# A change to a kernel

A Trainium2 kernel in raw Bass. Each change is traced through the code before it is run; then its result is given, and at the end why.

## The inputs

From the reference program:

~~~python
D_MODEL = 1024
BATCH = 1
SEQ = 256
DEPTH = 1
DEC_BATCH = 8
DEC_SEQ = 1
PAST_LEN = 2048
PAGE_SIZE = 128
N_META = 16
DN_HEADS = 4
DN_DK = 128
DN_DV = 128
DN_QK_W = DN_HEADS * DN_DK
DN_V_W = DN_HEADS * DN_DV
DN_CONV = 4
DN_CHUNK = 64
RW_HEADS = 8
RW_N = 64
RW_W = RW_HEADS * RW_N
RW_W_RANK = 64
RW_A_RANK = 64
RW_G_RANK = 128
PEER_HEADS = 8
PEER_NKEYS = 128
PEER_N = PEER_NKEYS * PEER_NKEYS
PEER_QDIM = 256
PEER_HALF = PEER_QDIM // 2
PEER_TOPK = 16
PEER_BLOCK = 256
NORM_EPS = 1e-6
GN_EPS = 64e-5
N_QKV = 2 * DN_QK_W + DN_V_W
O_Z = N_QKV
O_BETA = O_Z + DN_V_W
O_ALPHA = O_BETA + DN_HEADS
O_RW = O_ALPHA + DN_HEADS
N_RW = 3 * RW_W + RW_W_RANK + RW_A_RANK + RW_G_RANK
O_GATE = O_RW + N_RW
N_IN = O_GATE + 2 * D_MODEL
kernel_name = 'hybrid_deltanet_rwkv7_peer_meta_step'
~~~

The reference program's inputs, by name, type and shape:

~~~text
x_prompt: float32 [1, 256, 1024]
x_sample: float32 [8, 1, 1024]
cache_dn_conv: float32 [1, 8, 3, 1536]
state_dn: float32 [1, 8, 4, 128, 128]
cache_rw_shift: float32 [1, 8, 1, 1792]
state_rw: float32 [1, 8, 8, 64, 64]
meta_tokens: float32 [16, 1024]
ln1: float32 [1, 1024]
w_in: float32 [1, 1024, 5896]
dn_conv_w: float32 [1, 4, 1536]
dn_a_log: float32 [1, 4]
dn_dt_bias: float32 [1, 4]
dn_norm_w: float32 [1, 128]
rw_mu: float32 [1, 1792]
rw_w0: float32 [1, 512]
rw_w2: float32 [1, 64, 512]
rw_a0: float32 [1, 512]
rw_a2: float32 [1, 64, 512]
rw_g2: float32 [1, 128, 512]
rw_k_k: float32 [1, 512]
rw_k_a: float32 [1, 512]
rw_r_k: float32 [1, 8, 64]
rw_gn_w: float32 [1, 512]
rw_gn_b: float32 [1, 512]
w_up_dn: float32 [1, 512, 1024]
w_up_rw: float32 [1, 512, 1024]
w_out: float32 [1, 1024, 1024]
ln2: float32 [1, 1024]
peer_wq: float32 [1, 1024, 2048]
peer_keys: float32 [1, 8, 2, 128, 128]
peer_u: float32 [1, 16384, 1024]
peer_v: float32 [1, 16384, 1024]
ln_f: float32 [1024]
~~~

## The kernel

This version passes the check below. Parts that the changes do not touch are left out, as marked.

~~~python
from contextlib import ExitStack
import concourse.bass as bass
from concourse import mybir
F32 = mybir.dt.float32
U32 = mybir.dt.uint32
ALU = mybir.AluOpType
ACT = mybir.ActivationFunctionType
AX = mybir.AxisListType.X
D = 1024
KT = D // 128
SEQ, META, NS = 256, 16, 8
PAD = 16
TC, NCH = 96, 3
NP = TC * NCH
NC = NP + NS
T0 = PAD + META
NX = NC - T0
DH, DK = 4, 128
RH, RN = 8, 64
NQKV, OZ, OBETA, ORW, NRW = 1536, 1536, 2048, 2056, 1792
OGATE = ORW + NRW
PH, PK, PT = 8, 128, 16
SLOT = 4096
NCAND = 54
PAIRS = [(0, 1, 16), (1, 1, 8), (2, 2, 5), (4, 4, 3), (8, 8, 1)]
LEVELS = 6
EDEC = float(2.718281828459045 ** -0.5)
GELU_C = 0.7978845608028654
NEG = -3.0e38
PAR = [("ln1", 8), ("conv", 48), ("mu", 14), ("w0", 4), ("a0", 4), ("k_k", 4), ("k_a", 4), ("r_k", 4),
       ("gn_w", 4), ("gn_b", 4), ("dn_norm", 1)]
PAR_AT = {name: sum(n for _, n in PAR[:i]) for i, (name, _) in enumerate(PAR)}
PAR_ROWS = sum(n for _, n in PAR)
class Steps:
    def __init__(self, eng, sem, base=0):
        self.eng, self.sem, self.n, self.base = eng, sem, 0, base
    def __call__(self, instruction):
        instruction.then_inc(self.sem, 1)
        self.n += 1
    def sync(self, lag=0):
        if self.n > lag:
            self.eng.wait_ge(self.sem, self.base + self.n - lag)
class Signal:
    def __init__(self, sem, before):
        self.sem, self.before = sem, before
    def at(self, n):
        return self.before + n
def series(sem, *counts):
    return [Signal(sem, sum(counts[:i])) for i in range(len(counts))]
def hybrid_step(nc, x_prompt, x_sample, cache_dn_conv, state_dn, cache_rw_shift, state_rw, meta_tokens, ln1, w_in,
# ... lines 51 to 53 left out
    with ExitStack() as ctx:
        sb_all = ctx.enter_context(nc.sbuf_tensor("sb_all", [128, 52900], F32))
        bank = [ctx.enter_context(nc.psum_tensor(f"bank{i}", [128, 512], F32)) for i in range(8)]
        def sem(name):
            return ctx.enter_context(nc.semaphore(name))
        def view(at, *shape):
            n = 1
            for s in shape:
                n *= s
            v = sb_all[:, at:at + n]
            if len(shape) == 2:
                v = v.rearrange("p (a b) -> p a b", a=shape[0])
            if len(shape) == 3:
                v = v.rearrange("p (a b c) -> p a b c", a=shape[0], b=shape[1])
            return v
        def psv(b, n, *shape, at=0):
            size = 1
            for s in shape:
                size *= s
            v = bank[b][0:n, at:at + size]
            if len(shape) == 2:
                v = v.rearrange("p (a b) -> p a b", a=shape[0])
            if len(shape) == 3:
                v = v.rearrange("p (a b c) -> p a b c", a=shape[0], b=shape[1])
            return v
        def row(v, n, *shape):
            return v.unsqueeze(len(v.shape)).broadcast_to([n, *shape])
        at = [0]
        def take(n):
            at[0] += n
            return at[0] - n
        W = take(3 * SLOT)
        wslot = [view(W + i * SLOT, KT, 512) for i in range(3)]
# ... lines 87 to 115 left out
        XN = take(KT * NC)
        xnT = view(XN, KT, NC)
        R = take(0)
        A, B, C, E, G, H = take(3588), take(4158), take(4144), take(4736), take(4608), take(2368)
        I1, I2, I3, I4, T = take(2304), take(1536), take(1536), take(1152), take(4608)
# ... lines 121 to 139 left out
        gate, bonus = view(H, 4, NC), view(H + 4 * NC, 4, NC)
        ar = view(G, 4, 2, NP)
        bb = view(G + 8 * NP, 4, NP)
        kb = view(W + SLOT + 3 * 2304, 4, NP)
        zs = [view(B + 3584, NX), view(B + 3584 + NX, NX), view(C + 12 * NC, NX), view(C + 12 * NC + NX, NX)]
        def gates(n):
            return view(G + 12 * NP + n * NX if n < 4 else G + (n - 4) * NX, NX)
        v_rw, b_rw, k_rw = view(T, 3, 512), view(T + 1536, 3, 512), view(T + 3072, 3, 512)
        qkv = view(C, 12, NC)
        sqb = view(B, 8, NC)
# ... lines 150 to 156 left out
        xx = view(E + 1152, 12, TC)
        yy = view(E + 2304, 12, TC)
        xT = view(B, 36, TC)
        akT, rbT, rkT = (view(W + SLOT + i * 2304, 24, TC) for i in range(3))
        s_dn_p = view(A, 512)
        s_rw_p = view(A + 512, 4, 64)
        r_buf, u_buf, o_buf = view(A + 768, 512), view(A + 1280, 512), view(A + 1792, 512)
        r_bufw, u_bufw = view(A + 2304, 512), view(A + 2816, 512)
        odn, orw = view(C, 4, NC), view(C + 4 * NC, 4, NC)
        sq_o, on_o = view(C + 8 * NC, 512), view(C + 8 * NC + 512, 512)
        yw_o, sqw_o = view(E + 3456, 512), view(E + 3968, 512)
        items = []
        def item(name, source, slot, width=512):
            use = sum(1 for i in items if i[2] == slot)
            items.append((name, source, slot, width, use))
        def wcols(w, lo, n):
            return w[0].rearrange("(k p) n -> p k n", p=128)[:, :, lo:lo + n]
        for name, lo, n, slot in (("r", ORW, 512, 0), ("kr", ORW + 512, 512, 1), ("vr", ORW + 1024, 512, 2),
                                  ("wag", ORW + 1536, 256, 0), ("q", 0, 512, 1), ("k", 512, 512, 2),
                                  ("v", 1024, 512, 0), ("z", OZ, 512, 0), ("g0", OGATE, 512, 0),
                                  ("g1", OGATE + 512, 512, 0), ("g2", OGATE + 1024, 512, 1),
                                  ("g3", OGATE + 1536, 512, 2)):
            item(name, wcols(w_in, lo, n), slot, n)
        item("updn", w_up_dn[0].rearrange("(k p) n -> p k n", p=128), 0)
        item("uprw", w_up_rw[0].rearrange("(k p) n -> p k n", p=128), 1)
        item("out0", wcols(w_out, 0, 512), 2)
        item("out1", wcols(w_out, 512, 512), 0)
        for i in range(4):
            item(f"wq{i}", wcols(peer_wq, 512 * i, 512), (i + 1) % 3)
        place = {i[0]: i for i in items}
        w_landed = [sem(f"w_landed{i}") for i in range(3)]
        x_in = sem("x_in")
# ... lines 189 to 192 left out
        vec_step = sem("vec_step")
# ... lines 194 to 199 left out
        proj_ready = sem("proj_ready")
        proj_used = sem("proj_used")
# ... lines 202 to 224 left out
        inv_x_used = sem("inv_x_used")
# ... lines 226 to 230 left out
        dn_r_done = sem("dn_r_done")
# ... lines 232 to 287 left out
        branches_ready = sem("branches_ready")
# ... lines 289 to 327 left out
        prwo = view(T + 3072, 8, 64)
        strw, prod = view(E, 32, 64), view(E + 2048, 16, 64)
        svp = view(E + 3072, 6, 64)
        vhalf, sa, yv = view(A + 3328, 32), view(A + 3360, 32), view(A + 3392, 32)
        ytok = view(G + 8 * NP, 512)
        st = view(E, 32, 128)
        gbs = view(I1, 8, 128)
        stok = view(I3, 2, 512)
        spread = view(I1, 8, 128)
        mm_ = view(A + 768, KT, NX)
        htok = view(T, 3, D)
        xn2 = view(C + 512, 3, D)
        xn2T = view(H, KT, NX)
# ... lines 341 to 345 left out
        zero512 = view(I4, 512)
        sc_all = view(E, 17, 256)
        uring = [view(A + j * D, D) for j in range(8)]
        vring = [view(W + (j if j < 4 else j + 4) * D, D) for j in range(8)]
        squares = view(G, D)
        diag = view(G + 8 * NX, 8, 128)
        onehot = view(G + 8 * NX + D, PT, NCAND)
        ORDER = (0, 2, 1)
        small = [T + 3072]
        def tiny(*shape):
            n = 1
            for s in shape:
                n *= s
            small[0] += n
            assert small[0] <= T + 4608
            return view(small[0] - n, *shape)
# ... lines 362 to 368 left out
        g1, g2 = tiny(PT), tiny(PT)
        selh, sel = tiny(8, 8), tiny(8)
        key_i = ctx.enter_context(nc.sbuf_tensor("key_i", [128, 2 * PT], U32))
        pos_i = ctx.enter_context(nc.sbuf_tensor("pos_i", [128, PT], U32))
        idx = ctx.enter_context(nc.sbuf_tensor("idx", [128, 2 * PT], U32))
        def emit_sample_rwkv(sp):
            sp.wait_ge(svt_ready.sem, svt_ready.at(6))
            for b in range(NS):
                for half in range(2):
                    p = 64 * half + 8 * b
                    sp.dma_start(svp[p:p + 8].rearrange("p x n -> p (x n)"),
                                 svt[b:b + 1].rearrange("p h x n -> p h (x n)")).then_inc(svp_in, 16)
            sp.wait_ge(svp_in, 16 * 16)
            for half in range(2):
                sp.dma_start(strw[64 * half:64 * half + 64],
                             state_rw[0].rearrange("b h v k -> (b h) v k")[:, 32 * half:32 * half + 32, :]
                             ).then_inc(strw_in, 16)
            sp.wait_ge(yv_ready, 1)
            for b in range(NS):
                for half in range(2):
                    p = 64 * half + 8 * b
                    sp.dma_start(ytok[b:b + 1].rearrange("p (h n) -> p h n", n=RN)[:, :, 32 * half:32 * half + 32],
                                 yv[p:p + 8]).then_inc(ytok_in, 16)
            for half in range(2):
                sp.dma_start(s_rw[0].rearrange("b h v k -> (b h) v k")[:, 32 * half:32 * half + 32, :],
                             strw[64 * half:64 * half + 64]).then_inc(strw_sent, 16)
        def emit_state_outputs(sp):
            sp.wait_ge(rw_yt_used, NCH)
            sp.wait_ge(dn_ot_used, NCH)
            sp.wait_ge(strw_sent, 32)
            sp.wait_ge(ssq_ready, 1)
            for h in range(DH):
                sp.dma_start(st[:, 8 * h:8 * h + 8, :], state_dn[0, :, h].rearrange("b k v -> k b v")).then_inc(st_in, 16)
            sp.wait_ge(dn_s_done, NCH)
            sp.dma_start(p_dn[0, 0].rearrange("h k v -> k h v"),
                         s_dn_p.rearrange("p (h v) -> p h v", h=4)).then_inc(state_sent, 16)
            sp.wait_ge(pst_ready.sem, pst_ready.at(1))
            sp.dma_start(p_rw[0, 0].rearrange("h v k -> v h k"), prwo[0:64]).then_inc(state_sent, 16)
        def emit_x_again(sp):
            for i in range(2):
                sp.dma_start(htok[:, i, :], x_prompt[0, 128 * i:128 * i + 128]).then_inc(x_again, 16)
            sp.dma_start(htok[0:NS, 2, :], x_sample[:, 0]).then_inc(x_again, 16)
        def emit_sample_states(sp):
            for h in range(DH):
                sp.wait_ge(outer_used, 2 * h + 2)
                sp.dma_start(s_dn[0, :, h].rearrange("b k v -> k b v"), st[:, 8 * h:8 * h + 8, :]).then_inc(st_sent, 16)
        def emit_norm_rows(sp):
            sp.wait_ge(branches_ready, 1)
            sp.dma_start(ln2row, ln2.broadcast_to([128, D])).then_inc(rows_in, 16)
            sp.dma_start(lnfrow, ln_f.rearrange("(a d) -> a d", a=1).broadcast_to([128, D])).then_inc(rows_in, 16)
# ... lines 419 to 433 left out
        def held(eng, s, value):
            eng.wait_ge(s, value)
            eng.sem_inc(held_steps, 1)
        def gather(pool, ring, landed, table, p, j, n):
            pool.indirect_dma_start(ring[j % 8][0:n], None, table[0],
                                    bass.IndirectOffsetOnAxis(ap=idx[0:n, PT * p + j:PT * p + j + 1], axis=0)
                                    ).then_inc(landed[j % 8], 16)
        def pool_unit(pool, u, p, n=128):
            pool.wait_ge(idx_ready, u + 1)
            pool.sem_inc(held_steps, 1)
            for ring, landed, table, free in ((uring, u_in, peer_u, u_free), (vring, v_in, peer_v, v_free)):
                for j in range(PT):
                    held(pool, free, 16 * u + (j + 1))
                    gather(pool, ring, landed, table, p, j, n)
# ... lines 448 to 451 left out
            def over_v(x):
                return svp[:, x, :].unsqueeze(1).broadcast_to([128, 16, 64])
            def over_k(x):
                return row(x, 128, 16, 64)
            def summed(out):
                n = 32
                while n > 1:
                    step(g.tensor_tensor(prod[:, :, 0:n], prod[:, :, 0:n], prod[:, :, n:2 * n], ALU.add))
                    step.sync()
                    n //= 2
                return g.tensor_tensor(out, prod[:, :, 0], prod[:, :, 1], ALU.add)
# ... lines 463 to 504 left out
        def pe_rest(pe, mm, project):
# ... lines 506 to 518 left out
            for i in range(8):
                ins = mm(psv(6, 128, NS, at=NS * i), gbs[0:NS, i, :], ident[0:NS, 0:NS])
            ins.then_inc(gbs_sum, 1)
            project("g1", T0)
            pe.wait_ge(kqp_ready, 1)
            pe.wait_ge(pst_ready.sem, pst_ready.at(1))
            mm(psv(7, 128, 32), ones, sdv[:, 2, :])
            for h in range(DH):
                pe.wait_ge(st_in, 64)
                for b in range(NS):
                    ins = mm(psv(5, 128, 2, at=2 * (8 * h + b)), st[:, 8 * h + b, :], sd[:, h:h + 5:4, b])
            ins.then_inc(sdn_mv, 1)
            project("g2", T0)
            pe.wait_ge(delta_ready, 1)
            mm(psv(6, 128, 32), ones, sdv[:, 5, :]).then_inc(osq_sum, 1)
            for h in range(DH):
                nc.tensor.transpose(psv(4, NS, 128, at=128 * h), sdv[:, 3, 8 * h:8 * h + 8], ident)
            for h in range(DH):
                ins = nc.tensor.transpose(psv(5, NS, 128, at=128 * h), sd[:, 4 + h, :], ident)
            ins.then_inc(tokd_t, 1)
            pe.wait_ge(oroot.sem, oroot.at(1))
            for n in range(8):
                h, half = n // 2, n % 2
                pe.wait_ge(spread_ready, h + 1)
                if n >= 4:
                    pe.wait_ge(outer_used, n - 3)
                mm(psv(4 + n % 4, 128, 4, 128), stok[0:NS, 1, 128 * h:128 * h + 128],
                   spread[0:NS, 4 * half:4 * half + 4, :]).then_inc(outer, 1)
            project("g3", T0)
            pe.wait_ge(proj_used, 46)
            pe.wait_ge(branches_ready, 1)
            for n in range(16):
                name, src = (("updn", odn), ("uprw", orw))[n // 8]
                if n % 8 == 0:
                    slot = wait_w(pe, name)
                    w = wslot[slot].rearrange("p k n -> p (k n)").rearrange("p (k n) -> p k n", k=4)
                if n >= 4:
                    pe.wait_ge(up_used, n - 3)
                f = n % 8
                for k in range(4):
                    ins = mm(psv(n % 4, 128, NX), w[:, k, f * 128:f * 128 + 128], src[:, k, T0:NC], start=k == 0, stop=k == 3)
                ins.then_inc(up_ready, 1)
            pe.wait_ge(keys_in, 16)
            pe.wait_ge(outer_used, 8)
            for n in range(4):
                for q in range(4):
# ... lines 565 to 569 left out
            for n in range(6):
                half, i = n // 3, n % 3
                if i == 0:
                    slot = wait_w(pe, f"out{half}")
                rows, cols = (128, slice(128 * i, 128 * i + 128)) if i < 2 else (NS, slice(SEQ, SEQ + NS))
                for k in range(KT):
# ... lines 576 to 611 left out
            def weigh(t, lhsT, rows, out_rows, j, start=False, stop=False):
                for half in range(2):
                    ins = mm(psv(2 * t + half, out_rows, 512), lhsT, vring[j % 8][0:rows, 512 * half:512 * half + 512],
                             start=start, stop=stop)
                return ins
# ... lines 617 to 638 left out
        def act_rest(act, step, fn, evacuate):
            act.wait_ge(pst_t, 1)
            fn(prwo[0:64].rearrange("p h k -> p (h k)"), psv(7, 64, 512)).then_inc(pst_ready.sem, 1)
            act.wait_ge(syt_t, 1)
            fn(orw[:, :, NP:NC], psv(4, 128, 4, NS)).then_inc(syt_used.sem, 1)
            act.wait_ge(gbs_sum, 1)
            step(fn(sdv[:, 1, :], psv(6, 128, 32, at=32)))
            fn(sdv[:, 0, :], psv(6, 128, 32), ACT.Exp).then_inc(egb_ready.sem, 1)
            evacuate([gates(4 + f) for f in range(4)], ACT.Sigmoid, NX)
            act.wait_ge(osq_sum, 1)
            fn(sdv[:, 6, :], psv(6, 128, 32), ACT.Sqrt, scale=1.0 / DK, bias=eps[:, 0:1]).then_inc(oroot.sem, 1)
            evacuate([gates(8 + f) for f in range(4)], ACT.Sigmoid, NX)
            act.wait_ge(tokd_t, 1)
            step(fn(stok[0:NS, 0, :], psv(4, NS, 512)))
            fn(stok[0:NS, 1, :], psv(5, NS, 512)).then_inc(tokd_ready.sem, 1)
            evacuate([gates(12 + f) for f in range(4)], ACT.Sigmoid, NX)
            for n in range(4):
                act.wait_ge(keys_t, 4)
                fn(keysT[:, 4 * n:4 * n + 4, :], psv(4 + n, 128, 4, 128)).then_inc(keys_ready.sem, 1)
# ... lines 658 to 671 left out
            for hp in range(4):
                for q in range(4):
# ... lines 674 to 676 left out
                    act.wait_ge(query_ready, n + 1)
                    fn(qT[:, hp % 2, q, :], psv(q, 128, NX)).then_inc(query_used.sem, 1)
                for i in range(3):
                    n = 3 * hp + i
# ... lines 681 to 686 left out
            def softmax_exp(u, p):
                act.wait_ge(cv_ready, u + 1)
                fn(gexp[:, p, :], cv, ACT.Exp, bias=ncv0, accum_out=gsum[:, p, :]).then_inc(gexp_ready, 1)
            def act_unit(u, p, n=128, last=False):
                act.wait_ge(gelu_in, u + 1)
                fn(g2[0:n], g1[0:n], ACT.Tanh, scale=GELU_C).then_inc(tanh_ready, 1)
                act.wait_ge(w_ready, u + 1)
                for j in range(PT):
                    act.wait_ge(v_free, 16 * u + (j + 1))
                    out, src = (diag[:, j % 8, :], ident) if n == 128 else (diag[0:n, j % 8, 0:NS], sel[0:n])
                    fn(out, src, scale=wgt[0:n, p, j:j + 1]).then_inc(diag_ready, 1)
                if not last:
                    softmax_exp(u + 1, 1 - p)
# ... lines 700 to 703 left out
            def final_root(order):
                i = ORDER[order]
                n = 128 if i < 2 else NS
                act.wait_ge(fsq, order + 1)
                step(fn(squares[0:n], htok[0:n, i, :], ACT.Square, accum_out=ss[0:n, i:i + 1]))
                step.sync()
                fn(rs[0:n, i:i + 1], ss[0:n, i:i + 1], ACT.Sqrt, scale=1.0 / D, bias=eps[0:n, 0:1]).then_inc(froot, 1)
# ... lines 711 to 719 left out
        def vec_rest(dve, step, v, tt, ts, stt, pc):
# ... lines 721 to 742 left out
            step(v.reciprocal(s32[6], s32[6]))
            step.sync()
            step(tt(odn[:, :, NP:NC], s48[4], s48[6], ALU.mult))
            dve.wait_ge(tokd_ready.sem, tokd_ready.at(1))
            for n in range(8):
                h, half = n // 2, n % 2
                if half == 0:
                    if h > 0:
# ... lines 751 to 758 left out
                    if b < 3:
                        step(ins)
                ins.then_inc(outer_used, 1)
            dve.wait_ge(proj_used, 30)
            for h in range(DH):
                step(stt(odn[:, h, T0:NC], odn[:, h, T0:NC], pc("dn_norm"), zs[h], ALU.mult, ALU.mult))
            dve.wait_ge(syt_used.sem, syt_used.at(1))
            for f in range(4):
                step(ts(orw[:, f, T0:NC], orw[:, f, T0:NC], pc("gn_w", f), pc("gn_b", f), ALU.mult, ALU.add))
            step.sync()
            step(tt(orw[:, :, T0:NC], orw[:, :, T0:NC], bonus[:, :, T0:NC], ALU.add))
            step.sync()
            tt(orw[:, :, T0:NC], orw[:, :, T0:NC], gate[:, :, T0:NC], ALU.mult).then_inc(branches_ready, 1)
            dve.wait_ge(proj_used, 46)
            for n in range(16):
                dve.wait_ge(up_ready, n + 1)
                f, p = n % 8, psv(n % 4, 128, NX)
                if n < 8:
                    tt(mm_[:, f, :], p, gates(f), ALU.mult).then_inc(up_used, 1)
                else:
                    tt(gates(n), p, gates(n), ALU.mult).then_inc(up_used, 1)
                    dve.wait_ge(up_used, n + 1)
                    tt(mm_[:, f, :], mm_[:, f, :], gates(n), ALU.add).then_inc(merged, 1)
            dve.wait_ge(x_again, 48)
            for n in range(6):
# ... lines 784 to 789 left out
            for i, n in enumerate((128, 128, NS)):
                dve.wait_ge(hroot, i + 1)
                step(v.reciprocal(rs[0:n, i:i + 1], rs[0:n, i:i + 1]))
                step.sync()
                stt(xn2[0:n, i, :], htok[0:n, i, :], rs[0:n, i:i + 1], ln2row[0:n], ALU.mult, ALU.mult).then_inc(xn2_ready, 1)
            dve.wait_ge(consts, 2)
            step(v.tensor_reduce(sel, selh.rearrange("p h b -> p b h"), AX, ALU.add))
# ... lines 797 to 799 left out
            NTOP = 32
            def topk(u, p, src, first=False):
                k = Steps(dve, topk_step, u * NTOP)
                def sync():
                    held(dve, topk_step, k.base + k.n)
# ... lines 805 to 858 left out
            NGELU = 5
# ... lines 860 to 884 left out
            def unit(i, first, q, t, n=128):
                u, p = i * 2 + (first + q), (first + q) % 2
                experts(u, p, xn2[:, t, :])
                topk(u + 1, 1 - p, flat[:, bass.ds(i * 512 + (first + q + 1) * 256, 256)].rearrange("p (x n) -> p x n", x=2))
# ... lines 889 to 916 left out
        TILE_ROWS = [128, 128, NS + META]
        def ccols(c):
            return slice(c * TC, (c + 1) * TC)
        def wait_w(eng, name):
            _, _, slot, _, use = place[name]
            eng.wait_ge(w_landed[slot], 16 * (use + 1))
            return slot
        freed, tiles = {}, 0
# ... lines 925 to 928 left out
            freed[name] = (proj_ready, tiles)
        freed.update(updn=(up_ready, 8), uprw=(up_ready, 16), out0=(h_ready, 3), out1=(h_ready, 6),
                     wq0=(query_ready, 4), wq1=(query_ready, 8), wq2=(query_ready, 12))
        block = ctx.enter_context(nc.Block())
        @block.sync
        def _(sp):
            sp.dma_start(xtok[:, 0, :], x_prompt[0, 0:128]).then_inc(x_in, 16)
            sp.dma_start(xtok[:, 1, :], x_prompt[0, 128:256]).then_inc(x_in, 16)
            sp.dma_start(xtok[0:NS, 2, :], x_sample[:, 0]).then_inc(x_in, 16)
            sp.dma_start(xtok[NS:NS + META, 2, :], meta_tokens).then_inc(x_in, 16)
            srcs = {"ln1": ln1, "mu": rw_mu, "w0": rw_w0, "a0": rw_a0, "k_k": rw_k_k, "k_a": rw_k_a, "gn_w": rw_gn_w,
                    "gn_b": rw_gn_b, "dn_norm": dn_norm_w}
            for name, n in PAR:
                if name == "conv":
                    src = dn_conv_w[0].rearrange("j (f p) -> (j f) p", p=128)
                elif name == "r_k":
                    src = rw_r_k[0].rearrange("(f a) n -> f (a n)", a=2)
                else:
                    src = srcs[name][0].rearrange("(f p) -> f p", p=128)
                sp.dma_start(parrow[PAR_AT[name]:PAR_AT[name] + n, :], src).then_inc(par_in, 16)
            sp.dma_start(cconv[0:24, :], cache_dn_conv[0].rearrange("b j n -> (b j) n")).then_inc(small_in, 16)
            sp.dma_start(cshift[0:8, :], cache_rw_shift[0, :, 0]).then_inc(small_in, 16)
            for n, (name, src, slot, width, use) in enumerate(items):
                if name == "g2":
                    sp.wait_ge(rw_y, 2 * NCH)
                if use > 0:
                    before = [i[0] for i in items if i[2] == slot][use - 1]
                    sp.wait_ge(*freed[before])
                if name in ("updn", "uprw"):
                    dst = wslot[slot].rearrange("p k n -> p (k n)").rearrange("p (k n) -> p k n", k=4)
                else:
                    dst = wslot[slot][:, :, 0:width]
                sp.dma_start(dst, src).then_inc(w_landed[slot], 16)
                if n == 0:
                    sp.dma_start(lora[0:64, :], rw_w2[0]).then_inc(small_in, 16)
                    sp.dma_start(lora[64:128, :], rw_a2[0]).then_inc(small_in, 16)
                    sp.dma_start(g2w, rw_g2[0]).then_inc(small_in, 16)
                    sp.dma_start(dtb, dn_dt_bias.broadcast_to([128, 4])).then_inc(small_in, 16)
                    sp.dma_start(alog, dn_a_log.broadcast_to([128, 4])).then_inc(small_in, 16)
                    sp.dma_start(wba, wcols(w_in, OBETA, 8)).then_inc(small_in, 16)
                if name == "v":
                    sp.wait_ge(shift_ready.sem, shift_ready.at(4))
                    sp.dma_start(p_shift[0], shift_out[0:1, :]).then_inc(shift_sent, 16)
                    sp.dma_start(s_shift[0, :, 0], shift_out[1:9, :]).then_inc(shift_sent, 16)
                    sp.dma_start(s_conv[0, :, 0:2], cache_dn_conv[0, :, 1:3]).then_inc(out_dma, 16)
                    sp.wait_ge(conv_ready.sem, conv_ready.at(3))
                    sp.dma_start(p_conv[0, 0], conv_out[0:3, :]).then_inc(conv_sent, 16)
                    sp.dma_start(s_conv[0, :, 2], conv_out[3:11, :]).then_inc(conv_sent, 16)
                if name == "g1":
                    emit_sample_rwkv(sp)
                if name == "g3":
                    emit_state_outputs(sp)
                if name == "updn":
                    emit_x_again(sp)
                if name == "out0":
                    emit_sample_states(sp)
                    sp.dma_start(keysT, peer_keys[0].rearrange("h s n c -> n (h s) c")).then_inc(keys_in, 16)
                if name == "out1":
                    emit_norm_rows(sp)
            emit_peer_io(sp)
        @block.gpsimd
        def _(pool):
            step = Steps(pool, pool_step)
            for t, v in ((ones, 1.0), (ident, 0.0), (halves, 0.0), (incl, 1.0), (strict, 1.0),
                         (level, 0.0), (reset, 1.0), (ba, 0.0), (prw[:, :, 0:1 + PAD], 0.0),
                         (pre[:, :, 0:3 + PAD], 0.0), (xnT[:, :, 0:PAD], 0.0)):
                step(nc.gpsimd.memset(t, v))
            step(nc.gpsimd.memset(eps[:, 0:1], 1e-6))
            step(nc.gpsimd.memset(eps[:, 1:2], DK * 1e-6))
            step(nc.gpsimd.memset(eps[:, 2:3], 64e-5))
            step.sync()
            step(nc.gpsimd.affine_select(out=ident, in_=ident, pattern=[[-1, 128]], compare_op=ALU.not_equal,
                                         fill=1.0, base=0, channel_multiplier=1))
            step.sync()
            step(nc.gpsimd.memset(halves[0:64, 0:64], 1.0))
            step.sync()
            step(nc.gpsimd.memset(halves[64:128, 64:128], 1.0))
            step.sync()
            step(nc.gpsimd.affine_select(out=incl, in_=incl, pattern=[[1, TC]], compare_op=ALU.is_ge, fill=0.0,
                                         base=0, channel_multiplier=-1))
            step(nc.gpsimd.affine_select(out=strict, in_=strict, pattern=[[1, TC]], compare_op=ALU.is_gt, fill=0.0,
                                         base=0, channel_multiplier=-1))
            for c in range(NCH):
                step(nc.gpsimd.memset(reset[:, c * TC:c * TC + 1], 0.0))
            odd = []
            for l in range(LEVELS + 1):
                b = 1 << l
                if TC % (2 * b) == 0:
                    odd.append((level[:, l, :].rearrange("p (m s r) -> p m s r", s=2, r=b)[:, :, 1, :], b, TC // (2 * b)))
                else:
                    n = min(b, TC - b)
                    odd.append((level[:, l, b:b + n].rearrange("p (m r) -> p m r", m=1), b, 1))
            for v, b, m in odd:
                step(nc.gpsimd.memset(v, 1.0))
            step.sync()
            for v, b, m in odd:
                step(nc.gpsimd.affine_select(out=v, in_=v, pattern=[[-2 * b, m], [0, v.shape[2]]],
                                             compare_op=ALU.is_ge, fill=0.0, base=0, channel_multiplier=1))
            step.sync()
            for v, b, m in odd:
                step(nc.gpsimd.affine_select(out=v, in_=v, pattern=[[2 * b, m], [0, v.shape[2]]],
                                             compare_op=ALU.is_ge, fill=0.0, base=b - 1, channel_multiplier=-1))
            step.sync()
            nc.gpsimd.memset(gtmp, 0.0).then_inc(consts, 1)
            sample_rwkv(pool, step)
            pool_peer(pool, step)
        @block.tensor
        def _(pe):
            def mm(out, lhsT, rhs, start=True, stop=True, **kw):
                return nc.tensor.matmul(out, lhsT, rhs, start=start, stop=stop, **kw)
# ... lines 1039 to 1060 left out
            def project(name, first=PAD, banks=0, part=(0, 4)):
                slot = wait_w(pe, name)
                for f in range(part[0], min(part[1], place[name][3] // 128)):
                    b = banks + tile[0] % 4
                    if tile[0] >= 4:
                        pe.wait_ge(proj_used, tile[0] - 3)
                    for k in range(KT):
                        ins = mm(psv(b, 128, NC - first), wslot[slot][:, k, f * 128:(f + 1) * 128], xnT[:, k, first:NC],
                                 start=k == 0, stop=k == KT - 1)
                    ins.then_inc(proj_ready, 1)
                    tile[0] += 1
# ... lines 1072 to 1160 left out
            def rw_matrix(b, src, g, c, par):
                for s in range(2):
                    f = 2 * g + s
                    rows = slice(64 * par, 64 * par + 64)
                    ins = mm(psv(b, TC, 2, TC, at=2 * TC * s), src[rows, f, ccols(c)], ar[rows, f, :, ccols(c)])
                return ins
# ... lines 1167 to 1170 left out
                rw_matrix(n % 6, kb, n // 6, n % 6 // 2, n % 2).then_inc(rwm_ready.sem, 1)
            pe.wait_ge(rwm_used, 12)
            pe.wait_ge(prw_ready.sem, prw_ready.at(6))
            for g in range(3):
                if g > 0:
                    for n in range(6):
                        pe.wait_ge(inv_z_used, 18 * g)
                        rw_matrix(n, bb, g - 1, n // 2, n % 2).then_inc(rwb_ready, 1)
                    pe.wait_ge(rwb_used, 6 * g)
                for l in range(LEVELS + 1):
                    for s in range(3):
                        n = (g * LEVELS + l - 1) * 3 + s
                        if l >= 1:
                            pe.wait_ge(inv_c, g * LEVELS + l)
                            pe.wait_ge(inv_x_used, (g * LEVELS + l - 1) * 3 + s + 1)
                            for q in range(4):
                                m = 4 * s + q
# ... lines 1188 to 1194 left out
                                m = 4 * s + q
                                ins = mm(psv(3 + s, TC, TC, at=TC * q), yy[0:TC, m, :], xT[0:TC, 12 * g + m, :])
                            ins.then_inc(inv_z, 1)
                    for s in range(3):
                        n = (g * LEVELS + l - 1) * 3 + s
                        if l < LEVELS:
                            nx = (g * LEVELS + l) * 3 + s
                            if l == 0:
                                pe.wait_ge(inv_first, g + 1)
                            else:
                                pe.wait_ge(inv_z_used, n + 1)
                            if nx >= 2:
                                pe.wait_ge(inv_x_used, nx - 1)
                            for q in range(4):
                                ins = nc.tensor.transpose(psv(6 + nx % 2, TC, TC, at=TC * q),
                                                          xT[0:TC, 12 * g + 4 * s + q, :], ident[0:TC, 0:TC])
                            ins.then_inc(inv_x, 1)
            pe.wait_ge(inv_x_used, 18 * 3)
            for x in range(6):
                if x >= 2:
                    pe.wait_ge(svt_ready.sem, svt_ready.at(x - 1))
# ... lines 1216 to 1220 left out
            for c in range(NCH):
                def xTm(m):
                    return xT[0:TC, m, :]
# ... lines 1224 to 1236 left out
                ins.then_inc(rw_r, 1)
                pe.wait_ge(dn_r_done, c + 1)
                for h in range(DH):
                    ins = mm(psv(1, TC, 128, at=128 * h), xTm(4 * c + h), r_buf[0:TC, 128 * h:128 * h + 128])
# ... lines 1241 to 1290 left out
        def _(act):
            step = Steps(act, act_step)
            def fn(out, in_, func=ACT.Copy, **kw):
                return nc.scalar.activation(out, in_, func, **kw)
# ... lines 1295 to 1308 left out
            def evacuate(dests, func=ACT.Copy, n=NC - PAD, banks=0):
                for d in dests:
                    act.wait_ge(proj_ready, tile[0] + 1)
                    fn(d, psv(banks + tile[0] % 4, 128, n), func).then_inc(proj_used, 1)
                    tile[0] += 1
# ... lines 1314 to 1410 left out
            for g in range(3):
                for l in range(LEVELS + 1):
                    for s in range(3):
                        if l >= 1:
                            act.wait_ge(inv_y, (g * LEVELS + l - 1) * 3 + s + 1)
                            fn(yy[0:TC, 4 * s:4 * s + 4, :], psv(s, TC, 4, TC)).then_inc(inv_y_used, 1)
                    for s in range(3):
                        if l < LEVELS:
                            nx = (g * LEVELS + l) * 3 + s
                            act.wait_ge(inv_x, nx + 1)
                            fn(xx[0:TC, 4 * s:4 * s + 4, :], psv(6 + nx % 2, TC, 4, TC)).then_inc(inv_x_used, 1)
            act.wait_ge(inv_z, 18 * 3)
            act.wait_ge(inv_c, 18)
            for x in range(6):
                act.wait_ge(svt_t, x + 1)
                fn(svt[0:NS, :, x, :], psv(6 + x % 2, NS, RH, RN)).then_inc(svt_ready.sem, 1)
            for c in range(NCH):
                for par_ in range(2):
                    act.wait_ge(rw_r, c + 1)
                    src = psv(4 + par_, TC, 4, 64)
                    fn(r_bufw[0:TC].rearrange("p (f s v) -> p f s v", f=4, s=2)[:, :, par_, :], src).then_inc(rw_r_done, 1)
                act.wait_ge(rw_u, c + 1)
                fn(u_bufw[0:TC], psv(6, TC, 512), scale=-1.0).then_inc(rw_u_done, 1)
                act.wait_ge(dn_o, c + 1)
                step(fn(o_buf[0:TC], psv(2, TC, 512)))
# ... lines 1436 to 1444 left out
                act.wait_ge(dn_ot, c + 1)
                fn(odn[:, :, ccols(c)], psv(2, 128, 4, TC)).then_inc(dn_ot_used, 1)
                act.wait_ge(rw_yt, c + 1)
                fn(orw[:, :, ccols(c)], psv(4, 128, 4, TC)).then_inc(rw_yt_used, 1)
            act.wait_ge(ssq_ready, 1)
            fn(stat[0:NS, 40:48], stat[0:NS, 32:40], ACT.Sqrt, scale=1.0 / RN, bias=eps[0:NS, 2:3]).then_inc(sroot.sem, 1)
# ... lines 1451 to 1456 left out
            def pc(name, f=0, n=1):
                return par[:, PAR_AT[name] + f:PAR_AT[name] + f + n]
# ... lines 1459 to 1609 left out
            def pair(base, g, n):
                m = 12 * g + 4 * (n // 2) + n % 2
                return base[0:TC, m:m + 3:2, :]
# ... lines 1613 to 1721 left out
_INS = ["x_prompt", "x_sample", "cache_dn_conv", "state_dn", "cache_rw_shift", "state_rw", "meta_tokens", "ln1", "w_in",
# ... lines 1723 to 1725 left out
_OUTS = [(1, 256, 1024), (8, 1, 1024), (1, 1, 3, 1536), (1, 1, 4, 128, 128), (1, 1, 1, 1792), (1, 1, 8, 64, 64),
         (1, 8, 3, 1536), (1, 8, 4, 128, 128), (1, 8, 1, 1792), (1, 8, 8, 64, 64)]
def kernel(**inputs):
# ... lines 1729 to 1734 left out
    for name in _INS:
        a = _np.ascontiguousarray(inputs[name])
        arrays[f"in_{name}"] = a
        args.append(nc.dram_tensor(f"in_{name}", a.shape, _mybir.dt.from_np(a.dtype), kind="ExternalInput").ap())
    for i, shape in enumerate(_OUTS):
        args.append(nc.dram_tensor(f"out_{i}", shape, _mybir.dt.float32, kind="ExternalOutput").ap())
# ... lines 1741 to 1744 left out
~~~

## The check

Each version is built for the chip and then run in the instruction-level simulator with its race detector on. The run must end, and the outputs must be finite and agree with the reference within bounds. A version can fail by a data race, a semaphore race, a deadlock, NaN or inf, wrong values, a read of memory that it has not written, or a refusal by the build. The simulator fills memory that was never written with NaN and refuses most reads of bytes that still belong to an earlier tile.

## Change 1, to the kernel above

~~~diff
--- before.py
+++ after.py
@@ -143,7 +143,7 @@
         kb = view(W + SLOT + 3 * 2304, 4, NP)
         zs = [view(B + 3584, NX), view(B + 3584 + NX, NX), view(C + 12 * NC, NX), view(C + 12 * NC + NX, NX)]
         def gates(n):
-            return view(G + 12 * NP + n * NX if n < 4 else G + (n - 4) * NX, NX)
+            return view(G + 12 * NP + n * NX if n < 4 else A + (n - 4) * NX if n < 12 else G + (n - 12) * NX, NX)
         v_rw, b_rw, k_rw = view(T, 3, 512), view(T + 1536, 3, 512), view(T + 3072, 3, 512)
         qkv = view(C, 12, NC)
         sqb = view(B, 8, NC)
@@ -158,10 +158,11 @@
         yy = view(E + 2304, 12, TC)
         xT = view(B, 36, TC)
         akT, rbT, rkT = (view(W + SLOT + i * 2304, 24, TC) for i in range(3))
-        s_dn_p = view(A, 512)
-        s_rw_p = view(A + 512, 4, 64)
-        r_buf, u_buf, o_buf = view(A + 768, 512), view(A + 1280, 512), view(A + 1792, 512)
-        r_bufw, u_bufw = view(A + 2304, 512), view(A + 2816, 512)
+        S = A + 8 * NX
+        s_dn_p = view(S, 512)
+        s_rw_p = view(S + 1024, 4, 64)
+        r_buf, u_buf, o_buf = view(S + 512, 512), view(G + 8 * NP, 512), view(G + 8 * NP + 512, 512)
+        r_bufw, u_bufw = view(W + SLOT + 3 * 2304, 512), view(W + SLOT + 3 * 2304 + 512, 512)
         odn, orw = view(C, 4, NC), view(C + 4 * NC, 4, NC)
         sq_o, on_o = view(C + 8 * NC, 512), view(C + 8 * NC + 512, 512)
         yw_o, sqw_o = view(E + 3456, 512), view(E + 3968, 512)
@@ -174,15 +175,15 @@
         for name, lo, n, slot in (("r", ORW, 512, 0), ("kr", ORW + 512, 512, 1), ("vr", ORW + 1024, 512, 2),
                                   ("wag", ORW + 1536, 256, 0), ("q", 0, 512, 1), ("k", 512, 512, 2),
                                   ("v", 1024, 512, 0), ("z", OZ, 512, 0), ("g0", OGATE, 512, 0),
-                                  ("g1", OGATE + 512, 512, 0), ("g2", OGATE + 1024, 512, 1),
-                                  ("g3", OGATE + 1536, 512, 2)):
+                                  ("g1", OGATE + 512, 512, 0), ("g2", OGATE + 1024, 512, 0),
+                                  ("g3", OGATE + 1536, 512, 0)):
             item(name, wcols(w_in, lo, n), slot, n)
-        item("updn", w_up_dn[0].rearrange("(k p) n -> p k n", p=128), 0)
-        item("uprw", w_up_rw[0].rearrange("(k p) n -> p k n", p=128), 1)
-        item("out0", wcols(w_out, 0, 512), 2)
-        item("out1", wcols(w_out, 512, 512), 0)
+        item("updn", w_up_dn[0].rearrange("(k p) n -> p k n", p=128), 1)
+        item("uprw", w_up_rw[0].rearrange("(k p) n -> p k n", p=128), 2)
+        item("out0", wcols(w_out, 0, 512), 0)
+        item("out1", wcols(w_out, 512, 512), 1)
         for i in range(4):
-            item(f"wq{i}", wcols(peer_wq, 512 * i, 512), (i + 1) % 3)
+            item(f"wq{i}", wcols(peer_wq, 512 * i, 512), (i + 2) % 3)
         place = {i[0]: i for i in items}
         w_landed = [sem(f"w_landed{i}") for i in range(3)]
         x_in = sem("x_in")
@@ -328,13 +329,13 @@
         prwo = view(T + 3072, 8, 64)
         strw, prod = view(E, 32, 64), view(E + 2048, 16, 64)
         svp = view(E + 3072, 6, 64)
-        vhalf, sa, yv = view(A + 3328, 32), view(A + 3360, 32), view(A + 3392, 32)
-        ytok = view(G + 8 * NP, 512)
+        vhalf, sa, yv = (view(S + 1280 + 32 * i, 32) for i in range(3))
+        ytok = view(I3, 512)
         st = view(E, 32, 128)
         gbs = view(I1, 8, 128)
         stok = view(I3, 2, 512)
         spread = view(I1, 8, 128)
-        mm_ = view(A + 768, KT, NX)
+        mm_ = view(B, KT, NX)
         htok = view(T, 3, D)
         xn2 = view(C + 512, 3, D)
         xn2T = view(H, KT, NX)
@@ -346,7 +347,7 @@
         zero512 = view(I4, 512)
         sc_all = view(E, 17, 256)
         uring = [view(A + j * D, D) for j in range(8)]
-        vring = [view(W + (j if j < 4 else j + 4) * D, D) for j in range(8)]
+        vring = [view(W + j * D, D) for j in range(8)]
         squares = view(G, D)
         diag = view(G + 8 * NX, 8, 128)
         onehot = view(G + 8 * NX + D, PT, NCAND)
@@ -371,7 +372,7 @@
         key_i = ctx.enter_context(nc.sbuf_tensor("key_i", [128, 2 * PT], U32))
         pos_i = ctx.enter_context(nc.sbuf_tensor("pos_i", [128, PT], U32))
         idx = ctx.enter_context(nc.sbuf_tensor("idx", [128, 2 * PT], U32))
-        def emit_sample_rwkv(sp):
+        def emit_sample_rwkv_in(sp):
             sp.wait_ge(svt_ready.sem, svt_ready.at(6))
             for b in range(NS):
                 for half in range(2):
@@ -383,7 +384,9 @@
                 sp.dma_start(strw[64 * half:64 * half + 64],
                              state_rw[0].rearrange("b h v k -> (b h) v k")[:, 32 * half:32 * half + 32, :]
                              ).then_inc(strw_in, 16)
+        def emit_sample_rwkv_out(sp):
             sp.wait_ge(yv_ready, 1)
+            sp.wait_ge(dn_r_done, 1)
             for b in range(NS):
                 for half in range(2):
                     p = 64 * half + 8 * b
@@ -392,13 +395,14 @@
             for half in range(2):
                 sp.dma_start(s_rw[0].rearrange("b h v k -> (b h) v k")[:, 32 * half:32 * half + 32, :],
                              strw[64 * half:64 * half + 64]).then_inc(strw_sent, 16)
-        def emit_state_outputs(sp):
+        def emit_states_in(sp):
             sp.wait_ge(rw_yt_used, NCH)
             sp.wait_ge(dn_ot_used, NCH)
             sp.wait_ge(strw_sent, 32)
             sp.wait_ge(ssq_ready, 1)
             for h in range(DH):
                 sp.dma_start(st[:, 8 * h:8 * h + 8, :], state_dn[0, :, h].rearrange("b k v -> k b v")).then_inc(st_in, 16)
+        def emit_state_outputs(sp):
             sp.wait_ge(dn_s_done, NCH)
             sp.dma_start(p_dn[0, 0].rearrange("h k v -> k h v"),
                          s_dn_p.rearrange("p (h v) -> p h v", h=4)).then_inc(state_sent, 16)
@@ -519,7 +523,7 @@
             for i in range(8):
                 ins = mm(psv(6, 128, NS, at=NS * i), gbs[0:NS, i, :], ident[0:NS, 0:NS])
             ins.then_inc(gbs_sum, 1)
-            project("g1", T0)
+            project("g3", T0, part=(0, 2))
             pe.wait_ge(kqp_ready, 1)
             pe.wait_ge(pst_ready.sem, pst_ready.at(1))
             mm(psv(7, 128, 32), ones, sdv[:, 2, :])
@@ -528,7 +532,7 @@
                 for b in range(NS):
                     ins = mm(psv(5, 128, 2, at=2 * (8 * h + b)), st[:, 8 * h + b, :], sd[:, h:h + 5:4, b])
             ins.then_inc(sdn_mv, 1)
-            project("g2", T0)
+            project("g3", T0, part=(2, 4))
             pe.wait_ge(delta_ready, 1)
             mm(psv(6, 128, 32), ones, sdv[:, 5, :]).then_inc(osq_sum, 1)
             for h in range(DH):
@@ -537,14 +541,13 @@
                 ins = nc.tensor.transpose(psv(5, NS, 128, at=128 * h), sd[:, 4 + h, :], ident)
             ins.then_inc(tokd_t, 1)
             pe.wait_ge(oroot.sem, oroot.at(1))
-            for n in range(8):
+            def outer_product(n):
                 h, half = n // 2, n % 2
                 pe.wait_ge(spread_ready, h + 1)
                 if n >= 4:
                     pe.wait_ge(outer_used, n - 3)
                 mm(psv(4 + n % 4, 128, 4, 128), stok[0:NS, 1, 128 * h:128 * h + 128],
                    spread[0:NS, 4 * half:4 * half + 4, :]).then_inc(outer, 1)
-            project("g3", T0)
             pe.wait_ge(proj_used, 46)
             pe.wait_ge(branches_ready, 1)
             for n in range(16):
@@ -558,6 +561,8 @@
                 for k in range(4):
                     ins = mm(psv(n % 4, 128, NX), w[:, k, f * 128:f * 128 + 128], src[:, k, T0:NC], start=k == 0, stop=k == 3)
                 ins.then_inc(up_ready, 1)
+                if n < 8:
+                    outer_product(n)
             pe.wait_ge(keys_in, 16)
             pe.wait_ge(outer_used, 8)
             for n in range(4):
@@ -644,14 +649,13 @@
             act.wait_ge(gbs_sum, 1)
             step(fn(sdv[:, 1, :], psv(6, 128, 32, at=32)))
             fn(sdv[:, 0, :], psv(6, 128, 32), ACT.Exp).then_inc(egb_ready.sem, 1)
-            evacuate([gates(4 + f) for f in range(4)], ACT.Sigmoid, NX)
+            evacuate([gates(12), gates(13)], ACT.Sigmoid, NX)
+            evacuate([gates(14), gates(15)], ACT.Sigmoid, NX)
             act.wait_ge(osq_sum, 1)
             fn(sdv[:, 6, :], psv(6, 128, 32), ACT.Sqrt, scale=1.0 / DK, bias=eps[:, 0:1]).then_inc(oroot.sem, 1)
-            evacuate([gates(8 + f) for f in range(4)], ACT.Sigmoid, NX)
             act.wait_ge(tokd_t, 1)
             step(fn(stok[0:NS, 0, :], psv(4, NS, 512)))
             fn(stok[0:NS, 1, :], psv(5, NS, 512)).then_inc(tokd_ready.sem, 1)
-            evacuate([gates(12 + f) for f in range(4)], ACT.Sigmoid, NX)
             for n in range(4):
                 act.wait_ge(keys_t, 4)
                 fn(keysT[:, 4 * n:4 * n + 4, :], psv(4 + n, 128, 4, 128)).then_inc(keys_ready.sem, 1)
@@ -743,8 +747,19 @@
             step(v.reciprocal(s32[6], s32[6]))
             step.sync()
             step(tt(odn[:, :, NP:NC], s48[4], s48[6], ALU.mult))
+            dve.wait_ge(proj_used, 30)
+            step.sync()
+            for h in range(DH):
+                step(stt(odn[:, h, T0:NC], odn[:, h, T0:NC], pc("dn_norm"), zs[h], ALU.mult, ALU.mult))
+            dve.wait_ge(syt_used.sem, syt_used.at(1))
+            for f in range(4):
+                step(ts(orw[:, f, T0:NC], orw[:, f, T0:NC], pc("gn_w", f), pc("gn_b", f), ALU.mult, ALU.add))
+            step.sync()
+            step(tt(orw[:, :, T0:NC], orw[:, :, T0:NC], bonus[:, :, T0:NC], ALU.add))
+            step.sync()
+            tt(orw[:, :, T0:NC], orw[:, :, T0:NC], gate[:, :, T0:NC], ALU.mult).then_inc(branches_ready, 1)
             dve.wait_ge(tokd_ready.sem, tokd_ready.at(1))
-            for n in range(8):
+            def new_states(n):
                 h, half = n // 2, n % 2
                 if half == 0:
                     if h > 0:
@@ -759,22 +774,13 @@
                     if b < 3:
                         step(ins)
                 ins.then_inc(outer_used, 1)
-            dve.wait_ge(proj_used, 30)
-            for h in range(DH):
-                step(stt(odn[:, h, T0:NC], odn[:, h, T0:NC], pc("dn_norm"), zs[h], ALU.mult, ALU.mult))
-            dve.wait_ge(syt_used.sem, syt_used.at(1))
-            for f in range(4):
-                step(ts(orw[:, f, T0:NC], orw[:, f, T0:NC], pc("gn_w", f), pc("gn_b", f), ALU.mult, ALU.add))
-            step.sync()
-            step(tt(orw[:, :, T0:NC], orw[:, :, T0:NC], bonus[:, :, T0:NC], ALU.add))
-            step.sync()
-            tt(orw[:, :, T0:NC], orw[:, :, T0:NC], gate[:, :, T0:NC], ALU.mult).then_inc(branches_ready, 1)
             dve.wait_ge(proj_used, 46)
             for n in range(16):
                 dve.wait_ge(up_ready, n + 1)
                 f, p = n % 8, psv(n % 4, 128, NX)
                 if n < 8:
                     tt(mm_[:, f, :], p, gates(f), ALU.mult).then_inc(up_used, 1)
+                    new_states(n)
                 else:
                     tt(gates(n), p, gates(n), ALU.mult).then_inc(up_used, 1)
                     dve.wait_ge(up_used, n + 1)
@@ -929,6 +935,7 @@
             freed[name] = (proj_ready, tiles)
         freed.update(updn=(up_ready, 8), uprw=(up_ready, 16), out0=(h_ready, 3), out1=(h_ready, 6),
                      wq0=(query_ready, 4), wq1=(query_ready, 8), wq2=(query_ready, 12))
+        FILL = [(name, f) for name in ("g1", "g2") for f in range(4)]
         block = ctx.enter_context(nc.Block())
         @block.sync
         def _(sp):
@@ -949,8 +956,11 @@
             sp.dma_start(cconv[0:24, :], cache_dn_conv[0].rearrange("b j n -> (b j) n")).then_inc(small_in, 16)
             sp.dma_start(cshift[0:8, :], cache_rw_shift[0, :, 0]).then_inc(small_in, 16)
             for n, (name, src, slot, width, use) in enumerate(items):
-                if name == "g2":
+                if name == "updn":
+                    emit_sample_rwkv_in(sp)
+                    emit_sample_rwkv_out(sp)
                     sp.wait_ge(rw_y, 2 * NCH)
+                    emit_states_in(sp)
                 if use > 0:
                     before = [i[0] for i in items if i[2] == slot][use - 1]
                     sp.wait_ge(*freed[before])
@@ -974,12 +984,10 @@
                     sp.wait_ge(conv_ready.sem, conv_ready.at(3))
                     sp.dma_start(p_conv[0, 0], conv_out[0:3, :]).then_inc(conv_sent, 16)
                     sp.dma_start(s_conv[0, :, 2], conv_out[3:11, :]).then_inc(conv_sent, 16)
-                if name == "g1":
-                    emit_sample_rwkv(sp)
-                if name == "g3":
-                    emit_state_outputs(sp)
                 if name == "updn":
                     emit_x_again(sp)
+                if name == "uprw":
+                    emit_state_outputs(sp)
                 if name == "out0":
                     emit_sample_states(sp)
                     sp.dma_start(keysT, peer_keys[0].rearrange("h s n c -> n (h s) c")).then_inc(keys_in, 16)
@@ -1171,6 +1179,22 @@
                 rw_matrix(n % 6, kb, n // 6, n % 6 // 2, n % 2).then_inc(rwm_ready.sem, 1)
             pe.wait_ge(rwm_used, 12)
             pe.wait_ge(prw_ready.sem, prw_ready.at(6))
+            fill = FILL[:]
+            def fill_half(half):
+                if not fill:
+                    return
+                name, f = fill[0]
+                slot = wait_w(pe, name)
+                t = tile[0]
+                if half == 0:
+                    pe.wait_ge(proj_used, t - 1)
+                for k in range(4 * half, 4 * half + 4):
+                    ins = mm(psv(6 + t % 2, 128, NX), wslot[slot][:, k, f * 128:(f + 1) * 128], xnT[:, k, T0:NC],
+                             start=k == 0, stop=k == KT - 1)
+                if half == 1:
+                    ins.then_inc(proj_ready, 1)
+                    tile[0] += 1
+                    fill.pop(0)
             for g in range(3):
                 if g > 0:
                     for n in range(6):
@@ -1195,6 +1219,8 @@
                                 m = 4 * s + q
                                 ins = mm(psv(3 + s, TC, TC, at=TC * q), yy[0:TC, m, :], xT[0:TC, 12 * g + m, :])
                             ins.then_inc(inv_z, 1)
+                    if 1 <= l < LEVELS:
+                        fill_half(0)
                     for s in range(3):
                         n = (g * LEVELS + l - 1) * 3 + s
                         if l < LEVELS:
@@ -1203,13 +1229,14 @@
                                 pe.wait_ge(inv_first, g + 1)
                             else:
                                 pe.wait_ge(inv_z_used, n + 1)
-                            if nx >= 2:
-                                pe.wait_ge(inv_x_used, nx - 1)
                             for q in range(4):
-                                ins = nc.tensor.transpose(psv(6 + nx % 2, TC, TC, at=TC * q),
+                                ins = nc.tensor.transpose(psv(s, TC, TC, at=TC * q),
                                                           xT[0:TC, 12 * g + 4 * s + q, :], ident[0:TC, 0:TC])
                             ins.then_inc(inv_x, 1)
-            pe.wait_ge(inv_x_used, 18 * 3)
+                    if 1 <= l < LEVELS:
+                        fill_half(1)
+            assert not fill
+            pe.wait_ge(proj_used, 42)
             for x in range(6):
                 if x >= 2:
                     pe.wait_ge(svt_ready.sem, svt_ready.at(x - 1))
@@ -1418,7 +1445,11 @@
                         if l < LEVELS:
                             nx = (g * LEVELS + l) * 3 + s
                             act.wait_ge(inv_x, nx + 1)
-                            fn(xx[0:TC, 4 * s:4 * s + 4, :], psv(6 + nx % 2, TC, 4, TC)).then_inc(inv_x_used, 1)
+                            fn(xx[0:TC, 4 * s:4 * s + 4, :], psv(s, TC, 4, TC)).then_inc(inv_x_used, 1)
+                    if 1 <= l < LEVELS and tile[0] < 34 + len(FILL):
+                        act.wait_ge(proj_ready, tile[0] + 1)
+                        fn(gates(tile[0] - 30), psv(6 + tile[0] % 2, 128, NX), ACT.Sigmoid).then_inc(proj_used, 1)
+                        tile[0] += 1
             act.wait_ge(inv_z, 18 * 3)
             act.wait_ge(inv_c, 18)
             for x in range(6):
~~~

### Trace

1. Hunks in order.
   - `gates(4..11)` move to A, `gates(12..15)` to G.
   - State buffers move to `S = A + 8*NX`, `u_buf`/`o_buf` over `bb`, `r_bufw`/`u_bufw` over `kb`.
   - Weight items change slots; g1, g2 and g3 all use slot 0.
   - `vhalf`/`sa`/`yv` move to S, `ytok` to I3, `mm_` to B, `vring` to slots 0 and 1.
   - SP emitters are split, and `dn_r_done >= 1` is added.
   - PE projects g3 in two parts; outer products join the updn loop; Act and DVE follow.
   - `FILL`: eight g1/g2 tiles run inside the inversion in banks 6/7; inversion transposes move to bank s.

2. Extents, with NC=296, NX=264, NP=288. `gates(4..11)` cover A+0..2112. S=A+2112: `s_dn_p` to 2624, `r_buf` to 3136, `s_rw_p` to 3392, the three vectors to 3488, under 3588. `u_buf`, `o_buf` are G+2304..3328, below `gates(0)` at 3456. `r_bufw`, `u_bufw` are W+SLOT+6912..7936, inside slot 2 and above `rkT`. `mm_` is B+0..2112, below `zs` at 3584. No two live names printed here collide.

3. Do the new buffers over `kb` and `bb` hit live data? PE reads `kb` in `rw_matrix(n % 6, kb, ...)` and `bb` at the heads of g=1 and g=2. Act writes `r_bufw` after `rw_r`, signalled by later PE work. The Trainium skill's TensorE page says matmuls complete in program order, so these reads are finished. `u_buf` is likewise a product of the chunk loop.

4. Bank s in the inversion. At g=0, l=0 transposes write banks 0..2; earlier matrices were drained by `rwm_used >= 12`. At l=1, y for s waits `inv_x_used >= s+1` before overwriting bank s. Act then copies y out. All three z groups read `yy` before the transposes start; the wait for that copy is in lines left out, but it is needed by z. Middle trip g=1, l=3, s=1: y waits (6+2)*3+2=26 and the transpose is nx=28; the removed `nx - 1` wait protected only the old 6/7 rotation. Last: g=2, l=6 waits 52..54, so the removed `inv_x_used >= 54` is subsumed. At g>0, `rw_matrix` waits `inv_z_used >= 18*g`, and `rwb_used` drains banks before l=0 transposes.

5. Fills. FILL has 8 tiles; l=1..5 in three groups gives 15 opportunities, so five go in g=0 and three in g=1; the assert holds. The final old tile count is 46 with three four-tile g items in `pe_rest`, so this stretch starts at 34. t=34 uses bank 6, t=35 bank 7; t=36 waits `proj_used >= 35`, which proves tile 34 evacuated. t=41 waits 40. Act maps tile 34 to `gates(4)` and 41 to `gates(11)`. First use of banks 6/7 comes after the same PE waits that guarded the old unwaited nx=0,1.

6. Does splitting a group across transposes spoil accumulation? k=0..3 and k=4..7 stay in bank 6 or 7, the transposes between are in banks 0..2. The PSUM page gives clearing as confined to the written bank, so the open group keeps its bits. svt later waits `proj_used >= 42` before banks 6/7.

7. Deadlock among fills: PE signals fill at the level's end; Act waits for it after that level's x copies. PE's next y needs those copies, already issued. SP loads g2 once `proj_ready >= 38` and g3 at 42; neither is behind the sample work, now placed at updn. Slot 0 counts: g1 96, g2 112, g3 128; each next DMA is issued only after the previous item's last tile.

8. Do gates in A hit `pre`? A has 3588 = 12*299 words, and its zero prefix suggests convolution input. The conv and inversion preparation in DVE are left out. Act's first write follows PE's l=1 work, which needs DVE's `inv_c`. No printed line reads `pre` after that point, so no collision is shown.

9. `ytok` at I3 waits for `dn_r_done >= 1`. I3's earlier name is left out; 1536 words equals three 512-word chunks, which fits a first chunk consumed by the first r step. `stok` reuses I3 only after sample normalisation. The exact tenant cannot be confirmed.

10. SP now emits `emit_x_again` before `emit_state_outputs`, so its writes to T+0..3072 no longer follow `pst_ready`. T holds `v_rw` and `b_rw`. What remains is `rw_y >= 6`, `rw_yt_used >= 3`, `dn_ot_used >= 3`. The slot 2 load faces the same question for `u_bufw`. If the last state matmuls precede the y transposes on PE, in-order completion closes both; those lines are left out. This is the largest unseen dependency. `prwo` at T+3072 is outside `htok`.

11. Weight reuse: updn replaces q, uprw replaces k, out0 waits g3 at 46, out1 waits `up_ready >= 8`, wq0 waits 16, wq1 waits `h_ready >= 3`, wq2 6, wq3 `query_ready >= 4`. wq3 ends in slot 2, so `vring` in slots 0/1 avoids it, as the old layout avoided slot 1.

12. g3: tiles 42,43 use banks 2,3 and 44,45 use banks 0,1, the same banks as old tiles 34..37. Act takes all four before `osq_sum`; PE needs DVE's `kqp_ready` and SP's `st_in` meanwhile, neither dependent on Act's blocked position.

13. Interleaved loop. n=0: PE signals up 1, then waits `spread_ready >= 1`; DVE receives up 1, writes `mm_`, enters `new_states(0)`. n=2 needs spread 2, after outer 1 and 2. n=4 waits `up_used >= 1` and `outer_used >= 1`, both satisfiable; n=7 waits 4 and 4. Up uses banks 0..3 after `proj_used >= 46`, outer uses 4..7. No cycle appears, subject to the partly left-out body.

14. Earlier `branches_ready`: the added `step.sync()` orders the `odn` sample write before its scaling. SP's norm rows still follow `emit_sample_states`, which waits `outer_used >= 8`. `mm_` over `xT` follows `up_ready`, issued after all chunk matmuls.

15. No fault follows from the printed lines. The riskiest new access is `htok` and slot 2 being loaded over last-chunk RWKV operands; `rw_yt_used >= NCH` is the line expected to close it through PE order. A pass is forecast, with a data race as the chief alternative.

Verdict before the run: it passes the check (chance of passing: 77 in 100).

### Result

The version passed the check.

## Why change 1 passed

A near version failed with a data race:

~~~text
RaceCondition: Single-core race (core 0)
READ(sb_all) without proper synchronization with prior op WRITE(sb_all) which is DVE instruction #351, but this READ is only synchronized with DVE instructions through #350.
Prior Instruction I-6066 : DVE TensorTensor wait:S[vec_step]>=182 out=[dt.float32@sb_all_set+25175:[[52900, 128], [296, 4], [1, 8]]] in=[dt.float32@sb_all_set+14389:[[52900, 128], [1, 32]], dt.float32@sb_all_set+14453:[[52900, 128], [1, 32]]] op=AluOpType.mult  update:S[vec_step]++1
[cut]
~~~

From that version to this one:

~~~diff
--- before.py
+++ after.py
@@ -749,4 +749,5 @@
             step(tt(odn[:, :, NP:NC], s48[4], s48[6], ALU.mult))
             dve.wait_ge(proj_used, 30)
+            step.sync()
             for h in range(DH):
                 step(stt(odn[:, h, T0:NC], odn[:, h, T0:NC], pc("dn_norm"), zs[h], ALU.mult, ALU.mult))
~~~

The easiest place to break was the sample part of `odn`. DVE writes it with `step(tt(odn[:, :, NP:NC], s48[4], s48[6], ALU.mult))`, and the moved block then reads it in `stt(odn[:, h, T0:NC], ...)`. T0:NC is columns 32 to 296 and the write covers 288 to 296, so each scaling reads fresh data. `dve.wait_ge(proj_used, 30)` watches a counter that Act increments and says nothing of that DVE write. The added `step.sync()` waits on `vec_step` for every counted step, the `tt` included.

The near version lacks only that line. Its message names the writer I-6066: a multiply with 4 blocks of 8 at stride 296, which is `odn[:, :, NP:NC]`, started at `vec_step` 182. The reader was synchronized only through #350, not #351. The cut message does not print the reader; it is likely the first `stt` of the loop.

Before the change the `tokd_ready` wait and the eight-pass state loop stood between the two. A wait in that loop's partly left-out body likely protected the read.

The deciding rule, that program order on DVE does not make a same-engine read-after-write safe, is on the Trainium skill's VectorE page, which reports stale reads on trn2. The message shows the detector applying it, if the unprinted reader is that `stt`.

The trace in hindsight. The forecast was right. Step 14 decided it: "the added `step.sync()` orders the `odn` sample write before its scaling". It gave this one clause and did not say that moving the block took away the intervening loop. Step 10's "What remains" list is incomplete: `emit_states_in` also waits `strw_sent` 32 and `ssq_ready` 1. Steps 4, 8, 9, 10 and 13 leaned on left-out lines, step 9 on a guess about I3's tenant. The pass settles for the simulator that the loads over T and slot 2, `ytok` in I3, the gates in A and the interleaved loop raise no race or deadlock. Step 15 ranked the T and slot 2 loads riskiest, while the near run broke at `odn`.

To carry over. When a block on one engine is moved up next to the instruction that writes its input, check which wait lay in the code it jumped over. A wait on another engine's counter that says nothing of that write does not replace it.
